# A change to a kernel

A Trainium2 kernel in raw Bass. Each change is traced through the code before it is run; then its result is given, and at the end why.

## The inputs

From the reference program:

~~~python
D_MODEL = 1024
BATCH = 1
SEQ = 256
DEPTH = 1
HEAD_DIM = 64
D_MIX = D_MODEL
MOBA_HEADS = (D_MIX // 2) // HEAD_DIM
NSA_HEADS = (D_MIX // 2) // HEAD_DIM
NSA_KV_GROUPS = 2
MOBA_BLOCK = 256
MOBA_TOPK = 3
MOBA_QCHUNK = 32
NSA_CMP_LEN = 32
NSA_CMP_STRIDE = 16
NSA_CMP_HIDDEN = 256
NSA_SLC_BLOCK = 64
NSA_SLC_TOPN = 16
NSA_WINDOW = 512
NSA_QCHUNK = 64
NSA_N_GATES = 3
REL_BUCKETS = 32
REL_MAX_EXACT = REL_BUCKETS // 2
REL_MAX_DIST = 128
N_BIAS_HEADS = MOBA_HEADS + NSA_HEADS
D_FF = 2816
RMS_EPS = 1e-6
PROJ_SIZES = (MOBA_HEADS * HEAD_DIM,) * 3 + (NSA_HEADS * HEAD_DIM,) + (NSA_KV_GROUPS * HEAD_DIM,) * 6 + (NSA_HEADS * NSA_N_GATES,)
D_IN_PROJ = sum(PROJ_SIZES)
PROJ_SPLITS = tuple(int(s) for s in np.cumsum(PROJ_SIZES)[:-1])
MIX_WIDTH = D_MODEL
PLE_DIM = 256
DA_WIDTH = MIX_WIDTH // 2
DA_HEADS = 4
DA_V_DIM = DA_WIDTH // DA_HEADS
DA_HEAD_DIM = DA_V_DIM // 2
ROT_DIM = DA_HEAD_DIM // 4
ROPE_THETA = 500000.0
Q_BLOCK = 128
HG_HEADS = 4
CHUNK = 64
def setup_inputs(seed=0):
    out = dict(first_inputs(seed))
    for name, value in second_inputs(seed + 1).items():
        if name != "x":
            out[name + "_2"] = value
    return out
def setup_inputs(seed=0):
    import zlib
    import numpy as np
    out = dict(_drawn_inputs(seed))
    spreads = {}
    factors = {'cmp_pos_k': 3.38,
     'lam_q1_2': 6.765,
     'lam_k1_2': 5.739,
     'lam_q2_2': 174.272,
     'hg_lb_gamma_2': 3.766,
     'hg_norm_g_2': 2.847,
     'ffn_conv_b_2': 6.377,
     'norm_ple_g_2': 21.254,
     'lam_k2_2': 64.0,
     'da_subln_g_2': 3.359,
     'norm_ffn_g_2': 2.862}
    for name, (base, spread) in spreads.items():
        noise = np.random.default_rng([zlib.crc32(name.encode()), seed]).standard_normal(out[name].shape)
        drawn = base * np.exp(spread * noise) if base else spread * noise
        out[name] = jnp.asarray(drawn.astype(out[name].dtype))
    for name, factor in factors.items():
        out[name] = (out[name] * factor).astype(out[name].dtype)
    return out
~~~

## The kernel

This version passes the check below. Parts that the changes do not touch are left out, as marked.

~~~python
import math
from contextlib import ExitStack
import numpy as np
import concourse.bass as bass
from concourse import mybir
F32 = mybir.dt.float32
F32R = mybir.dt.float32r
BF16 = mybir.dt.bfloat16
I32 = mybir.dt.int32
ALU = mybir.AluOpType
ACT = mybir.ActivationFunctionType
AX = mybir.AxisListType
P = 128
S = 256
M = S // P
D = 1024
KT = D // P
DFF = 2816
HID = 256
STEPS = DFF // HID
HD = 64
UNIT = 1024
RING = 6
# ... lines 24 to 33 left out
U_KW = U_FFN1 + 6 * STEPS
U_KC = U_KW + 4
U_QB = U_KC + 4
# ... lines 37 to 40 left out
U_VA = U_KA + 4
U_OUT1 = U_VA + 4
U_FFN2 = U_OUT1 + 8
U_IN2 = U_FFN2 + 6 * STEPS
U_OUT2 = U_IN2 + 32
# ... lines 46 to 59 left out
REV = 384
# ... lines 61 to 81 left out
def program(nc, t, out):
    ctx = ExitStack()
    with ctx:
# ... lines 85 to 87 left out
        def sem(name):
            if name not in sems:
                sems[name] = ctx.enter_context(nc.semaphore(name))
            return sems[name]
# ... lines 92 to 98 left out
        hhi = sb("h_hi", 2 * S, F32R)
        hlo = sb("h_lo", 2 * S, F32R)
        sg = sb("sg", 2 * HID)
        hb = sb("hb", M * 2 * HID)
# ... lines 103 to 111 left out
        bank = [ctx.enter_context(nc.psum_tensor(f"bank{i}", [P, 512], F32)) for i in range(8)]
        def av(off, shape, p0=0, np_=P, tensor=arena, row=ARENA):
            n = 1
            for s_ in shape:
                n *= s_
            dims, step = [], n
            for s_ in shape:
                step //= s_
                dims.append([step, s_])
            return bass.AP(tensor=tensor[:].tensor, offset=p0 * row + off, ap=[[row, np_]] + dims)
# ... lines 122 to 151 left out
        VBD = a1.take(512)
        CS = a1.take(240)
        CE = a1.take(240)
        CET = a1.take(256)
# ... lines 156 to 181 left out
        SS, MS, RSTD = 0, 2, 4
        NM, DEN, RC, CF = 8, 160, 208, 256
        GATES = 32
        RST8, LB, OML, LBT, LAM, LAMT = 304, 308, 316, 324, 340, 344
        COS, SIN, TRIG = 352, 368, 384
        DNM, DDEN, DRC, CW = 0, 448, 464, 496
        QSS, QMS, QR = 80, 96, 112
        CMX, CDEN, CRC, CCF = 80, 96, 112, 128
        def sm(off, n=1, p0=0, np_=P):
            return small[p0:p0 + np_, off:off + n]
# ... lines 192 to 199 left out
        def fills_at(s_):
            return s_ < 10 and s_ % 2 == 0
# ... lines 202 to 216 left out
        BLOCK1_COLS = {U_KW: 2560, U_KC: 2048, U_QB: 1536, U_QA: 0, U_KA: 512, U_VA: 1024}
# ... lines 218 to 223 stand in the diff
        def halves_of(tensor, row, off, h):
            return raw_ap(tensor, row, off, [[2 * h, 64 // h], [1, h]])
        def grown(base, pr, h):
            return raw_ap(arena, ARENA, base + pr * 512, [[1024 + h, 2], [2 * h, 256 // h], [1, h]])
        def growth(pr, h, keys):
            tensor, row, off = T_AT[h]
            nb = 1024 // h
            if keys:
# ... lines 232 to 238 stand in the diff
        def _(sp):
# ... lines 240 to 341 left out
        def _(pe):
# ... lines 343 to 348 left out
            def k_unit(slot, j, banks, w=512):
                wh = whi[:, slot * UNIT:(slot + 1) * UNIT].rearrange("p (k n) -> p k n", k=2)
                wl = wlo[:, slot * UNIT:(slot + 1) * UNIT].rearrange("p (k n) -> p k n", k=2)
                for m in range(M):
                    for kk in range(2):
                        k = 2 * j + kk
# ... lines 355 to 361 stand in the diff
                            pe.wait_ge(sem("xlo_done"), ready + 2 * m + j // 2 + 1)
# ... lines 363 to 367 left out
                        for kk in range(2):
                            k = 2 * j + kk
                            last = three(bank[banks[m]][:, 0:w], xT(xhi, k, m), xT(xlo, k, m),
                                         wh[:, kk, 0:w], wl[:, kk, 0:w], k == 0, k == KT - 1)
                        if m == M - 1:
# ... lines 373 to 378 stand in the diff
                wh = whi[:, slot * UNIT:(slot + 1) * UNIT]
                wl = wlo[:, slot * UNIT:(slot + 1) * UNIT]
                for m in range(M):
                    for n in range(2):
                        a = slice(kt * S + m * P, kt * S + (m + 1) * P)
                        c = slice(n * 512, (n + 1) * 512)
                        mm = three(bank[2 + 2 * m + n][:, :], hhi[:, a], hlo[:, a], wh[:, c], wl[:, c],
                                   first, stop)
# ... lines 387 to 397 stand in the diff
                                   wlo[:, o:o + 512], False, b == 1)
                    if ch < 3:
                        mm.then_inc(sem("acc_full"), 1)
                    else:
# ... lines 402 to 408 stand in the diff
                        for m in range(M):
                            src = hb[:, m * 512 + g * HID + kt * P:m * 512 + g * HID + (kt + 1) * P]
                            mm = pe.transpose(bank[6 + g][:, kt * S + m * P:kt * S + (m + 1) * P], src, ident)
                mm.then_inc(sem("t_full"), 1)
            def ffn(f, base, conv=False):
                n0 = STEPS * f
                def gate_up(i):
                    for j in range(4):
                        pe.wait_ge(sem("lo_done"), i * 6 + (base + 4 + j - 6 + 1))
                        if j == 0:
                            pe.wait_ge(sem("h_done"), i * 2 + 2 * n0)
                        k_unit((base + 4 + j) % RING, j, (0, 1))
                        if j == 0:
# ... lines 422 to 446 stand in the diff
                    ready(c)
# ... lines 448 to 454 left out
            def norm_chunk(n, c):
# ... lines 456 to 466 left out
            def kblock(u, banks, w=512, between=None):
                for j in range(4):
                    pe.wait_ge(sem("lo_done"), u + j + 1)
                    k_unit((u + j) % RING, j, banks, w)
                    if between:
                        between(j)
            def tgroup(g, src):
# ... lines 474 to 479 stand in the diff
                mm.then_inc(sem("tg_full"), 1)
# ... lines 481 to 493 left out
            pe.transpose(bank[4][:, 0:8], rows_a[0:8, :], ident[0:8, 0:8]).then_inc(sem("gain0_full"), 1)
# ... lines 495 to 511 stand in the diff
                if not fill:
# ... lines 513 to 516 left out
                if j == 0:
                    free01(3 + b)
# ... lines 519 to 523 left out
            for s_, base in ((0, U_CK), (1, U_CV)):
                pe.wait_ge(sem("z_done"), s_ + 1)
                for j in range(4):
                    u = base + j
                    pe.wait_ge(sem("lo_done"), u + 1)
                    for kk in range(4):
# ... lines 530 to 532 left out
                        last = three(bank[4 + s_][0:30, 0:256], hhi[:, zs], hlo[:, zs],
                                     whi[:, c:c + 256], wlo[:, c:c + 256], k == 0, k == 15)
                    last.then_inc(sem("w_used"), 1)
# ... lines 536 to 560 left out
            pe.wait_ge(sem("tg_done"), 6)
# ... lines 562 to 569 left out
            filler()
            filler()
            pe.wait_ge(sem("ce_done"), 1)
            for m in range(M):
                mm = pe.transpose(bank[6][0:120, m * P:(m + 1) * P], av(CE + m * 120, [120]), ident)
# ... lines 575 to 587 stand in the diff
                    pe.wait_ge(sem("tg_done"), 10)
# ... lines 589 to 627 left out
            def out_proj(base, nxt):
                kblock(base, (2, 4))
                def between(m, j):
# ... lines 631 to 637 stand in the diff
                pe.wait_ge(sem("rot_done") if p >= 4 else sem("pk_done"), 6 * (p - 3) if p >= 4 else 2 * (p + 1))
                if g >= 2:
                    pe.wait_ge(sem(f"t2_done{g % 2}"), g // 2)
                for q in range(2):
                    for m in range(M):
                        src = av(STG2 + STG2_AT[p] * 1024 + m * 512 + (2 * (g % 2) + q) * P, [P])
                        mm = pe.transpose(bank[2 + g % 2][:, q * S + m * P:q * S + (m + 1) * P], src, ident)
                mm.then_inc(sem("t2_full"), 1)
            def level(n):
# ... lines 647 to 652 stand in the diff
                elif L == 1:
                    pe.wait_ge(sem("hq_init"), 1)
                else:
                    pe.wait_ge(sem("grown_dve"), 2 * (L - 2) + pr + 1)
                    if pr == 1:
                        pe.wait_ge(sem("grown_pool"), L - 1)
                if L >= 2:
                    pe.wait_ge(sem("at_done"), 2 * (L - 2) + pr + 1)
# ... lines 661 to 678 left out
                        mm = pe.matmul(b[:, c:c + P], k, q, start=True, stop=True)
# ... lines 680 to 694 stand in the diff
            level(17)
# ... lines 696 to 710 left out
            def da_out(h):
                pe.wait_ge(sem("dw_done"), 2 * h + 2)
                if h == 0:
                    pe.wait_ge(sem("pk_done"), 16)
# ... lines 715 to 742 left out
            norm_turn(0, xg, o_ready2, sem("ot_full"), sem("olo_done"), 4)
# ... lines 744 to 749 stand in the diff
                    mm = pe.transpose(bank[0][:, k * S + m * P:k * S + (m + 1) * P],
# ... lines 751 to 761 left out
        def _(act):
            def split(v):
                if v >= UNITS:
                    return
                slot = v % RING
                act.wait_ge(sem(f"landed{slot}"), 32 * (v // RING + 1))
                if v >= RING:
                    act.wait_ge(sem("w_used"), v - RING + 1)
                act.activation(whi[:, slot * UNIT:(slot + 1) * UNIT], raw[:, slot * UNIT:(slot + 1) * UNIT],
                               ACT.Copy).then_inc(sem("hi_done"), 1)
            def split_step(base, i, j):
# ... lines 773 to 775 left out
                act.wait_ge(sem("w_used"), i * 6 + (v0 - RING + 1))
                act.activation(whi[:, slot * UNIT:(slot + 1) * UNIT], raw[:, slot * UNIT:(slot + 1) * UNIT],
                               ACT.Copy).then_inc(sem("hi_done"), 1)
            def norm_hi(n, chunks=range(4)):
                for c in chunks:
                    act.wait_ge(sem("xg_done"), 4 * n + c + 1)
                    act.activation(chunk_T(xhi, c), chunk_T(xg, c), ACT.Copy).then_inc(sem("xhi_done"), 1)
            def stats(n, src):
                for m in range(M):
                    if 2 * n + m:
                        act.wait_ge(sem("ss_done"), 2 * n + m)
                    act.activation(junk[:, :], src[:, m * D:(m + 1) * D], ACT.Square,
                                   accum_out=sm(SS + m)).then_inc(sem("ss_done"), 1)
                act.wait_ge(sem("ms_done"), 2 * n + 2)
                act.activation(sm(RSTD, 2), sm(MS, 2), ACT.Sqrt).then_inc(sem("rstd_done"), 1)
                act.wait_ge(sem("rstd_done"), n + 1)
# ... lines 792 to 798 stand in the diff
                    for m in range(M):
                        act.activation(sg[:, m * HID:(m + 1) * HID], bank[m][:, 0:HID], ACT.Silu,
                                       scale=sm(RSTD + m)).then_inc(sem("silu_done"), 1)
                def h_hi(i):
                    act.wait_ge(sem("t_full"), i + n0)
                    act.activation(hhi[:, :], bank[6][:, :], ACT.Copy).then_inc(sem("hhi_done"), 1)
                def conv_mid(i):
                    act.wait_ge(sem("t_full"), i + n0)
                    act.wait_ge(sem("cw_done"), i + 0)
                    for b in range(2):
                        act.activation(cv[:, b * S:(b + 1) * S], bank[6][:, b * S:(b + 1) * S], ACT.Identity,
                                       scale=sm(CW + 2 + b), bias=sm(CW + 6 + b)).then_inc(sem("mid_done"), 1)
                def conv_gelu(i):
                    act.wait_ge(sem("taps_done"), i * 4)
                    act.activation(sg[:, :], cv[:, :], ACT.Gelu).then_inc(sem("gelu_done"), 1)
                def conv_hi(i):
                    act.wait_ge(sem("hm_done"), i + 0)
                    act.activation(hhi[:, :], cv[:, :], ACT.Copy).then_inc(sem("hhi_done"), 1)
                def step(i):
# ... lines 818 to 824 left out
                    else:
                        h_hi(i)
                        split_step(base, i, 1)
                        split_step(base, i, 2)
# ... lines 829 to 846 stand in the diff
            for m in range(M):
                act.wait_ge(sem(f"x_in{m}"), 16)
# ... lines 849 to 857 stand in the diff
# ... lines 858 to 862 left out
            def staged(p, u_end, cols=None):
# ... lines 864 to 875 stand in the diff
                    act.activation(av(STG, [6, 2, HD]), dup(b, 0, 6), ACT.Copy, scale=r).then_inc(sem("pj_done"), 1)
                elif p == 7:
                    act.activation(av(VA, [512]), b[:, :], ACT.Copy, scale=r).then_inc(sem("pj_done"), 1)
                else:
                    act.activation(av(STG, [512]), b[:, :], ACT.Copy, scale=r).then_inc(sem("pj_done"), 1)
# ... lines 881 to 887 stand in the diff
                split(u + 3 + RING)
            for s_, u in ((0, U_CK), (1, U_CV)):
                for j in range(4):
                    split(u + j + RING)
                if s_ == 0:
# ... lines 893 to 898 stand in the diff
            def exp(a):
                for m, (lo_, n) in enumerate(((0, P), (P, S))):
# ... lines 901 to 904 left out
                    act.activation(av(EX + o, [n]), av(SC + o, [n]), ACT.Exp, scale=-1.0,
                                   bias=sm(NM + 2 * (a % 2) + m),
                                   accum_out=sm(DEN + 2 * a + m)).then_inc(sem("exp_done"), 1)
            def pt_copy(a):
                act.wait_ge(sem("pt_full"), a + 1)
                if a >= 2:
                    act.wait_ge(sem("pv_full"), a - 1)
                act.activation(av(PT + (a % 2) * REV, [REV]), bank[6 + a % 2][:, 0:REV], ACT.Copy
                               ).then_inc(sem("pt_done"), 1)
            fill = [(b, u + j, j) for b, u in ((5, U_QA), (6, U_KA), (7, U_VA)) for j in range(4)]
            def filler():
                p, u, j = fill.pop(0)
                if j == 3:
                    staged(p, u + 1)
                split(u + RING)
# ... lines 920 to 922 left out
            for ht in range(2):
                act.activation(av(HIDV + 120 * ht, [2, 4, N_CMP]),
                               raw_ap(bank[7], 512, 30 * ht, [[N_CMP, 2], [0, 4], [1, N_CMP]]),
                               ACT.Copy).then_inc(sem("hidv_done"), 1)
            filler()
            filler()
            filler()
# ... lines 930 to 945 stand in the diff
                act.wait_ge(sem("ot_full"), c + 1)
                act.activation(chunk_T(xhi, c), bank4(6 + c % 2), ACT.Copy).then_inc(sem("ohi_done"), 1)
            def out_proj(base, nrm, st):
# ... lines 949 to 958 stand in the diff
            norm_hi(3)
            for b in range(2):
                split(U_FFN2 + 6 * STEPS - 2 + b + RING)
            stats(3, x)
            act.wait_ge(sem("nx_ready"), 16)
            stats(4, x)
            def staged2(p):
                u_end = U_IN2 + 4 * p + 4
                act.wait_ge(sem("w_used"), u_end)
                if STG2_FREE.get(p, 0):
                    act.wait_ge(sem("t2_full"), STG2_FREE[p])
                if p == 7:
                    for m in range(M):
                        act.activation(av(HGS + 512 * m, [512]), bank[m][:, :], ACT.Silu, scale=sm(RSTD + m)
                                       ).then_inc(sem("pk_done"), 1)
                    return
# ... lines 975 to 981 stand in the diff
                act.wait_ge(sem("t2_full"), g + 1)
                act.activation(av(TA + (1024 if fwd else 0) + (g % 2) * 512, [512]), bank[2 + g % 2][:, :],
                               ACT.Sigmoid).then_inc(sem("sig_done"), 1)
                act.activation(av(HK + (0 if fwd else 1024) + (g % 2) * 512, [512]), bank[2 + g % 2][:, :],
                               ACT.Sigmoid, scale=-1.0).then_inc(sem(f"t2_done{g % 2}"), 1)
            for p in range(8):
                for j in range(4):
# ... lines 989 to 996 stand in the diff
# ... lines 997 to 1002 left out
            for h in range(4):
# ... lines 1004 to 1007 left out
                act.activation(av(DWT, [512]), bank[h % 2][:, :], ACT.Copy).then_inc(sem("dwt_done"), 1)
# ... lines 1009 to 1015 left out
            for c in range(4):
                act.wait_ge(sem("ot_full"), 4 + c + 1)
                act.activation(chunk_T(xhi, c), bank4(6 + c % 2), ACT.Copy).then_inc(sem("ohi_done"), 1)
# ... lines 1019 to 1022 left out
            act.activation(hhi[:, :], bank[0][:, :], ACT.Copy).then_inc(sem("phi_done"), 1)
# ... lines 1024 to 1028 left out
            for n in range(2):
                if n == 0:
                    act.wait_ge(sem("w_used"), U_GATE + 4)
                for m in range(M):
                    if n == 1:
                        act.wait_ge(sem("tile0_full") if m == 0 else sem("w_used"), TILE0_ALL if m == 0 else UNITS)
                    act.activation(av(STG2 + 512 * (2 * n + m), [512]), bank[(0, 6)[n] + m][:, :], ACT.Sigmoid,
                                   scale=sm(RSTD + m)).then_inc(sem("gate_done"), 1)
# ... lines 1037 to 1044 left out
        def _(dve):
            def split(v):
                if v >= UNITS:
                    return
                s_ = slice((v % RING) * UNIT, (v % RING + 1) * UNIT)
                dve.wait_ge(sem("hi_done"), v + 1)
                dve.tensor_tensor(wlo[:, s_], raw[:, s_], whi[:, s_].bitcast(F32), ALU.subtract
                                  ).then_inc(sem("lo_done"), 1)
# ... lines 1053 to 1058 left out
            def scaled(n, gain, c):
                dve.wait_ge(sem("nt_full"), 4 * n + c + 1)
                g = cols_a[:, gain + 4 * (c % 2):gain + 4 * (c % 2) + 4].unsqueeze(2).to_broadcast([P, 4, P])
                dve.tensor_tensor(chunk_T(xg, c), bank4(6 + c % 2), g, ALU.mult).then_inc(sem("xg_done"), 1)
            def norm_x(n, gain, update):
# ... lines 1064 to 1067 left out
                scaled(n, gain, 3)
            def out_proj(base, n, gain):
                update = add_proj(base)
                for j in range(4):
                    split(base + j + RING)
                update(0)
                update(1)
# ... lines 1075 to 1086 stand in the diff
                dve.wait_ge(sem("ms_done"), 2 * n + 1)
                dve.reciprocal(sm(MS, 2), sm(MS, 2)).then_inc(sem("ms_done"), 1)
# ... lines 1089 to 1102 stand in the diff
                                                 ALU.mult, ALU.mult).then_inc(sem("h_done"), 1)
                def h_lo(i):
                    dve.wait_ge(sem("hhi_done"), i + n0)
                    dve.tensor_tensor(hlo[:, :], bank[6][:, :], hhi[:, :].bitcast(F32), ALU.subtract
                                      ).then_inc(sem("hlo_done"), 1)
                def conv_weights(i):
                    dve.wait_ge(sem("hlo_done"), i + (n0 - 1))
# ... lines 1110 to 1123 left out
                def conv_mul(i):
                    dve.wait_ge(sem("gelu_done"), i + 0)
                    dve.tensor_tensor(cv[:, :], sg[:, :], bank[7][:, :], ALU.mult).then_inc(sem("hm_done"), 1)
                def conv_lo(i):
                    dve.wait_ge(sem("hhi_done"), i + n0)
                    dve.tensor_tensor(hlo[:, :], cv[:, :], hhi[:, :].bitcast(F32), ALU.subtract
                                      ).then_inc(sem("hlo_done"), 1)
                def step(i):
# ... lines 1132 to 1139 left out
                    else:
                        split_step(base, i, 0)
                        h_lo(i)
                        split_step(base, i, 1)
                        split_step(base, i, 2)
# ... lines 1145 to 1153 stand in the diff
                with dve.Fori(1, STEPS) as i:
                    step(i)
                if conv:
                    conv_weights(STEPS)
# ... lines 1158 to 1165 stand in the diff
                        dve.wait_ge(sem("acc_full"), 3 * f + c + 1)
                    else:
                        dve.wait_ge(sem("w_used"), base + 6 * STEPS)
                    dve.scalar_tensor_tensor(x_chunk(c), bank[2 + c][:, :], half, x_chunk(c), ALU.mult, ALU.add
                                             ).then_inc(sem("nx_ready"), 1)
                return update
            def add_proj(base):
                def update(c):
                    if c == 1:
                        dve.wait_ge(sem("tile0_full"), TILE0_OUT[base])
                    else:
                        dve.wait_ge(sem("w_used"), base + 4 * (c % 2) + 4)
                    dve.tensor_tensor(x_chunk(c), bank[2 + c][:, :], x_chunk(c), ALU.add
                                      ).then_inc(sem("nx_ready"), 1)
# ... lines 1180 to 1205 left out
            def small_values():
# ... lines 1207 to 1226 left out
                dve.tensor_scalar(kk, kk, ROUND, None, ALU.subtract).then_inc(sem("trig"), 1)
# ... lines 1228 to 1238 left out
            def small_values_end():
# ... lines 1240 to 1250 left out
                dve.tensor_tensor(sm(LAM), sm(LAMT + 1), sm(LAMT), ALU.subtract).then_inc(sem("lamt"), 1)
                chain("lamt", 3)
# ... lines 1253 to 1268 stand in the diff
                elif p == 1:
# ... lines 1270 to 1275 left out
            def tg(g):
                dve.wait_ge(sem("tg_full"), g + 1)
                dve.tensor_copy(av(T_DEST[g], [512]), bank[2 + g % 2][:, :]).then_inc(sem("tg_done"), 1)
            def z(s_):
                dve.wait_ge(sem("tg_done"), 2 + s_)
# ... lines 1281 to 1291 left out
            def filler():
                p, u, j = fill.pop(0)
                if j == 3:
                    staged(p, u + 1)
                split(u + RING)
                if p > 5 and j < 2:
                    tg(6 + 2 * (p - 6) + j)
            for j in range(3):
# ... lines 1300 to 1318 stand in the diff
            split(U_QB + 3 + RING)
# ... lines 1320 to 1374 left out
            def o_out(a):
                dve.wait_ge(sem("pv_full"), a + 1)
                b = bank[6 + a % 2]
                if a < 16:
# ... lines 1379 to 1382 left out
                    for m in range(M):
                        o = xg[:, m * D + 512 + h * HD:m * D + 512 + (h + 1) * HD]
                        last = dve.scalar_tensor_tensor(o, b[:, REV + m * HD:REV + (m + 1) * HD],
                                                        sm(CF + 2 * a + m), o, ALU.mult, ALU.add)
                    last.then_inc(sem("o_done"), 1)
# ... lines 1388 to 1394 left out
            filler()
            filler()
# ... lines 1397 to 1399 left out
            dve.tensor_scalar(sm(CDEN, 16), sm(CDEN, 16), 0.5, None, ALU.max).then_inc(sem("cd"), 1)
# ... lines 1401 to 1427 stand in the diff
                    small_values_end()
            for c in range(4):
                dve.wait_ge(sem("ohi_done"), c + 1)
                dve.tensor_tensor(chunk_T(xlo, c), bank4(6 + c % 2), chunk_T(xhi, c).bitcast(F32), ALU.subtract
                                  ).then_inc(sem("olo_done"), 1)
            out_proj(U_OUT1, 2, R_GAIN + 16)
# ... lines 1434 to 1444 left out
            dve.tensor_copy(sm(RST8, 2), sm(RSTD, 2)).then_inc(sem("rst8_done"), 1)
            rstd(4)
            dve.wait_ge(sem("rst8_done"), 1)
            dve.tensor_tensor(sm(RSTD, 2), sm(RSTD, 2), sm(RST8, 2), ALU.mult).then_inc(sem("rst8_done"), 1)
            dve.wait_ge(sem("rst8_done"), 2)
            dve.tensor_scalar(sm(RST8, 2), sm(RSTD, 2), HD ** -0.5, None, ALU.mult).then_inc(sem("rst8_done"), 1)
            def staged2(p):
                if p == 7:
                    return
                dve.wait_ge(sem("w_used"), U_IN2 + 4 * p + 4)
                if STG2_FREE.get(p, 0):
                    dve.wait_ge(sem("t2_full"), STG2_FREE[p])
# ... lines 1457 to 1463 stand in the diff
                o = {0: QT0, 1: QT0 + 512, 6: DQT, 7: DQT + 512, 8: DKT, 9: DKT + 512}[g]
                dve.tensor_copy(av(o, [512]), bank[2 + g % 2][:, :]).then_inc(sem(f"t2_done{g % 2}"), 1)
            def forget(g):
                z = 0 if g < 4 else 1
                dve.wait_ge(sem("sig_done"), g - 1)
                for q in range(2):
                    hd = 2 * (g % 2) + q
                    o = av(TA + (1024 if z == 0 else 0) + hd * S, [S])
                    dve.tensor_scalar(o, o, sm(OML + 4 * z + hd), sm(LB + 4 * z + hd), ALU.mult, ALU.add
                                      ).then_inc(sem("f_done"), 1)
# ... lines 1474 to 1490 left out
            def level(n):
                L, pr = divmod(n, 2)
# ... lines 1493 to 1495 left out
                if 1 <= L <= 7:
# ... lines 1497 to 1500 left out
                    if L >= 2:
                        dve.wait_ge(sem("grown_dve"), 2 * (L - 2) + pr + 1)
# ... lines 1503 to 1518 left out
                else:
                    dve.tensor_copy(raw_ap(arena, ARENA, AT + pr * 1024 + P, [[512, 2], [P, 2], [1, P]]), data
                                    ).then_inc(sem("at_done"), 1)
            for p in range(8):
                for j in range(4):
# ... lines 1524 to 1534 stand in the diff
            level(16)
# ... lines 1536 to 1677 left out
                pool.wait_ge(sem("pk_done"), 2 * (p + 1))
# ... lines 1679 to 1705 left out
                pool.wait_ge(sem("pk_done"), 15 + m)
# ... lines 1707 to 1738 left out
~~~

## The check

Each version is built for the chip and then run in the instruction-level simulator with its race detector on. The run must end, and the outputs must be finite and agree with the reference within bounds. A version can fail by a data race, a semaphore race, a deadlock, NaN or inf, wrong values, a read of memory that it has not written, or a refusal by the build. The simulator fills memory that was never written with NaN and refuses most reads of bytes that still belong to an earlier tile. The race detector takes semaphore waits and drains, with what follows from them, as order. Queue order serves between TensorE's matmuls and transposes, except in the row-tile case below; on another engine it does not order a compute instruction's write after an earlier compute instruction's read, whatever the distance. It also counts as data races, when nothing orders them, two engines on one PSUM bank and 32-partition quadrant, reads included; two matmuls from different row tiles of one tiling mode into one bank and quadrant; and two Pool instructions in which different Q7 cores both read or both write the same 16 partitions, the cores being counted from each operand's start partition. A wait on an engine's compute instruction covers its earlier compute instructions. Most reads of SBUF or PSUM bytes last written under another tensor's name are refused, padding included.

## Change 1, to the kernel above

~~~diff
--- before.py
+++ after.py
@@ -218,6 +218,7 @@
         def x_chunk(c):
             m, n = divmod(c, 2)
             return x[:, m * D + n * 512:m * D + n * 512 + 512]
+        BANKS2 = [(4, 5) if p_ in (1, 3) else (0, 1) for p_ in range(8)]
         T2_FIRST = {0: 0, 1: 2, 2: 4, 4: 6, 5: 8}
         STG2_AT = {0: 0, 1: 1, 2: 0, 4: 1, 5: 0}
         STG2_FREE = {0: 0, 1: 0, 2: 2, 4: 4, 5: 6}
@@ -232,7 +233,7 @@
                 return raw_ap(tensor, row, off + nb + pr * 512 // h + 1, [[-(nb + 1), 2], [2, 256 // h], [0, h]])
             return raw_ap(tensor, row, off + pr * 512 // h + 1, [[nb - 1, 2], [2, 256 // h], [0, h]])
         ROW_LOADS = 11
-        TILE0_OUT, TILE0_ALL = {U_OUT1: 3, U_OUT2: 6}, 8
+        TILE0_FFN, TILE0_OUT, TILE0_ALL = (1, 4, 7), {U_OUT1: 3, U_OUT2: 6}, 8
         NX_BASE = {1: 0, 2: 4, 3: 8, 4: 16, 5: 20}
         block = ctx.enter_context(nc.Block())
         @block.sync
@@ -355,7 +356,7 @@
                         last = three(bank[banks[m]][:, 0:w], xT(xhi, k, m), xT(xlo, k, m),
                                      wh[:, kk, 0:w], wl[:, kk, 0:w], k == 0, k == KT - 1)
                 last.then_inc(sem("w_used"), 1)
-            def tile_passes(u, banks, w=512, ready=None, slots=None, between=None):
+            def tile_passes(u, banks, w=512, ready=None, nrm=None, between=None):
                 for m in range(M):
                     for j in range(4):
                         if ready is not None and j % 2 == 0:
@@ -373,6 +374,8 @@
                             last.then_inc(sem("w_used"), 1)
                         elif j == 3:
                             last.then_inc(sem("tile0_full"), 1)
+                        if nrm is not None and (m, j) == (0, 0):
+                            norm_chunk(nrm, 3)
                         if between:
                             between(m, j)
             def down_unit(slot, kt, first, stop=False):
@@ -387,11 +390,16 @@
                 mm.then_inc(sem("w_used"), 1)
             def down_last(f, base, nxt):
                 u = base + 6 * STEPS - 2
-                pe.wait_ge(sem("hlo_done"), STEPS * (f + 1))
                 pe.wait_ge(sem("lo_done"), u + 2)
+                if f < 2:
+                    pe.wait_ge(sem("hlo_half"), f + 1)
+                else:
+                    pe.wait_ge(sem("hlo_done"), STEPS * (f + 1))
                 for ch in range(4):
                     m, n = divmod(ch, 2)
                     for b in range(2):
+                        if f < 2 and (ch, b) == (0, 1):
+                            pe.wait_ge(sem("hlo_done"), STEPS * (f + 1))
                         o = ((u + b) % RING) * UNIT + n * 512
                         a = slice(b * S + m * P, b * S + (m + 1) * P)
                         mm = three(bank[2 + ch][:, :], hhi[:, a], hlo[:, a], whi[:, o:o + 512],
@@ -402,7 +410,6 @@
                         mm.then_inc(sem("w_used"), 2)
                     if ch >= 1:
                         norm_chunk(nxt, ch - 1)
-                norm_chunk(nxt, 3)
             def turn(f, conv):
                 for g in range(2 if conv else 1):
                     for kt in range(2):
@@ -422,25 +429,27 @@
                             if not (isinstance(i, int) and i == 1 and f == 0):
                                 pe.wait_ge(sem("hlo_done"), i + (n0 - 1))
                             turn(f, conv)
-                def down(i, first=False):
+                def down(i, first=False, last=False):
                     for b in range(2):
                         if b == 0:
                             pe.wait_ge(sem("hlo_done"), i + n0)
                         pe.wait_ge(sem("lo_done"), i * 6 + (base + 4 + 4 + b - 6 + 1))
                         down_unit((base + 8 + b) % RING, b, first and b == 0)
+                        if last and b == 0:
+                            pe.wait_ge(sem("h_done"), 2 * n0 + 2 * STEPS)
+                            turn(f, conv)
                 if f > 0:
                     pe.wait_ge(sem("h_done"), 2 * n0)
-                tile_passes(base, (0, 1), ready=4 * {0: 0, 1: 2, 2: 4}[f])
+                tile_passes(base, (0, 1), ready=(0, 8, 16)[f], nrm=(None, 2, 4)[f])
                 if f == 0:
                     columns()
                 gate_up(1)
                 down(1, first=True)
-                with pe.Fori(2, STEPS) as i:
+                with pe.Fori(2, STEPS - 1) as i:
                     gate_up(i)
                     down(i)
-                pe.wait_ge(sem("h_done"), 2 * n0 + 2 * STEPS)
-                pe.wait_ge(sem("hlo_done"), n0 + STEPS - 1)
-                turn(f, conv)
+                gate_up(STEPS - 1)
+                down(STEPS - 1, last=True)
                 down_last(f, base, (1, 3, 5)[f])
             def norm_turn(nrm, src, ready, full, free, count):
                 for c in range(4):
@@ -474,6 +483,8 @@
                 pe.wait_ge(sem("pj_done"), STG_AFTER[g])
                 if g >= 2:
                     pe.wait_ge(sem("tg_done"), g - 1)
+                if g == 8:
+                    pe.wait_ge(sem("ocmp_done"), 2)
                 for q in range(2):
                     for m in range(M):
                         mm = pe.transpose(bank[2 + g % 2][:, q * S + m * P:q * S + (m + 1) * P], src(m, q), ident)
@@ -495,17 +506,16 @@
             for c in range(4):
                 norm_chunk(0, c)
             ffn(0, U_FFN1)
-            tile_passes(U_KW, (0, 1), 280, ready=4)
+            tile_passes(U_KW, (0, 1), 280, ready=4, nrm=1)
             def stg_tile(m, q):
                 return av(STG + m * 768 + q * P, [P])
             def free01(n):
                 pe.wait_ge(sem("pj_done"), 2 * n)
+            kblock(U_KC, (4, 5), between=lambda j: tgroup(0, stg_tile) if j == 2 else None)
             free01(1)
-            kblock(U_KC, (0, 1), between=lambda j: tgroup(0, stg_tile) if j == 0 else None)
-            free01(2)
             def after_kc(j):
-                if j < 3:
-                    tgroup(1 + j, lambda m, q: stg_tile(m, 2 * j + q))
+                if j >= 1:
+                    tgroup(j, lambda m, q: stg_tile(m, 2 * j - 2 + q))
             kblock(U_QB, (0, 1), between=after_kc)
             fill = list(range(12))
             def filler():
@@ -575,13 +585,12 @@
             mm.then_inc(sem("cmp_full"), 1)
             filler()
             pe.wait_ge(sem("cet_done"), 1)
+            pe.wait_ge(sem("tg_done"), 8)
             for m in range(M):
-                mm = pe.matmul(bank[5 + 2 * m][:, :], av(CET + m * P, [P], 0, 120), av(VBD, [512], 0, 120),
+                mm = pe.matmul(bank[2 + m][:, :], av(CET + m * P, [P], 0, 120), av(VBD, [512], 0, 120),
                                start=True, stop=True)
             mm.then_inc(sem("cmp_full"), 1)
             def scores(a):
-                if a == 0:
-                    pe.wait_ge(sem("ocmp_done"), 2)
                 if a >= 2:
                     pe.wait_ge(sem("ttr_done"), 2 * (a - 1))
                 if a == 16:
@@ -631,7 +640,6 @@
                     if (m, j) in ((0, 2), (1, 0), (1, 1)):
                         norm_chunk(nxt, {(0, 2): 0, (1, 0): 1, (1, 1): 2}[m, j])
                 tile_passes(base + 4, (3, 5), between=between)
-                norm_chunk(nxt, 3)
             out_proj(U_OUT1, 2)
             ffn(1, U_FFN2)
             def tgroup2(g, p):
@@ -647,6 +655,8 @@
                 L, pr = divmod(n, 2)
                 b = bank[4 + 2 * (L % 2) + pr]
                 if L == 0:
+                    if pr == 0:
+                        pe.wait_ge(sem("pk_done"), 8)
                     pe.wait_ge(sem("ksum_done"), 1)
                     pe.wait_ge(sem("t2_done0"), 1)
                     pe.wait_ge(sem("t2_done1"), 1)
@@ -680,15 +690,16 @@
                 mm.then_inc(sem("lv_full"), 1)
             for p in range(8):
                 if p == 0:
-                    tile_passes(U_IN2, (0, 1), ready=12)
+                    tile_passes(U_IN2, (0, 1), ready=12, nrm=3)
                     continue
-                pe.wait_ge(sem("pk_done"), 2 * p)
+                if p >= 2:
+                    pe.wait_ge(sem("pk_done"), 2 * (p if p >= 5 else p - 1))
                 for j in range(4):
                     u = U_IN2 + 4 * p + j
                     pe.wait_ge(sem("lo_done"), u + 1)
-                    k_unit(u % RING, j, (0, 1))
-                    if j < 2 and p - 1 in T2_FIRST:
-                        tgroup2(T2_FIRST[p - 1] + j, p - 1)
+                    k_unit(u % RING, j, BANKS2[p])
+                    if j >= 2 and p - 1 in T2_FIRST:
+                        tgroup2(T2_FIRST[p - 1] + j - 2, p - 1)
                     if p >= 4:
                         level(4 * (p - 4) + j)
             level(16)
@@ -744,6 +755,7 @@
             pe.wait_ge(sem("olo_done"), 8)
             out_proj(U_OUT2, 4)
             ffn(2, U_FFN3, conv=True)
+            norm_chunk(5, 3)
             pe.wait_ge(sem("p_in"), 16 * M)
             for k in range(2):
                 for m in range(M):
@@ -792,7 +804,7 @@
             def ffn(f, base, nrm, conv=False):
                 n0 = STEPS * f
                 def halves(i):
-                    act.wait_ge(sem("w_used"), i * 6 + (base + 2) if not isinstance(i, int) else 6 * i + base + (4 if i == 0 else 2))
+                    act.wait_ge(sem("w_used"), i * 6 + (base + 2))
                     if conv:
                         act.activation(hb[:, 0:512], bank[0][:, :], ACT.Copy, scale=sm(RSTD)).then_inc(sem("h_done"), 1)
                         return
@@ -829,18 +841,32 @@
                     halves(i)
                     for j in range(3, 6):
                         split_step(base, i, j)
+                act.wait_ge(sem("tile0_full"), TILE0_FFN[f])
+                if conv:
+                    act.activation(hb[:, 0:512], bank[0][:, :], ACT.Copy, scale=sm(RSTD)).then_inc(sem("h_done"), 1)
+                else:
+                    act.activation(sg[:, 0:HID], bank[0][:, 0:HID], ACT.Silu, scale=sm(RSTD)).then_inc(sem("silu_done"), 1)
                 for j in range(3):
                     split(base + j + RING)
-                halves(0)
+                if not conv:
+                    act.wait_ge(sem("w_used"), base + 4)
+                    act.activation(sg[:, HID:2 * HID], bank[1][:, 0:HID], ACT.Silu,
+                                   scale=sm(RSTD + 1)).then_inc(sem("silu_done"), 1)
                 split(base + 3 + RING)
                 with act.Fori(1, STEPS) as i:
                     step(i)
                 if conv:
                     conv_mid(STEPS)
                     conv_gelu(STEPS)
+                    act.wait_ge(sem("w_used"), base + 6 * STEPS - 2)
                     conv_hi(STEPS)
-                else:
-                    h_hi(STEPS)
+                    return
+                act.wait_ge(sem("t_full"), n0 + STEPS)
+                for kt in range(2):
+                    if kt:
+                        act.wait_ge(sem("w_used"), base + 6 * STEPS - 2)
+                    act.activation(hhi[:, kt * S:(kt + 1) * S], bank[6][:, kt * S:(kt + 1) * S], ACT.Copy
+                                   ).then_inc(sem("hhi_done" if kt else "hhi_half"), 1)
             norm_hi(0)
             for v in range(RING):
                 split(v)
@@ -849,9 +875,9 @@
             stats(0, x)
             ffn(0, U_FFN1, 0)
             norm_hi(1)
+            stats(1, x)
             for b in range(2):
                 split(U_FFN1 + 6 * STEPS - 2 + b + RING)
-            stats(1, x)
             def small_functions():
                 act.wait_ge(sem("pre_exp"), 1)
                 act.activation(sm(LBT, 16), sm(LBT, 16), ACT.Exp).then_inc(sem("exp_pre"), 1)
@@ -864,12 +890,10 @@
                 if STG_FREE.get(p, 0):
                     act.wait_ge(sem("tg_full"), STG_FREE[p])
                 act.wait_ge(sem("w_used"), u_end)
-                r, b = sm(RSTD), bank[0]
+                r, b = sm(RSTD), bank[4 if p == 1 else 0]
                 if p == 0:
                     act.activation(av(VW, [P]), b[:, 128:256], ACT.Copy, scale=r)
-                    for m in range(M):
-                        act.activation(sm(GATES + 24 * m, 24), bank[m][:, 256:280], ACT.Sigmoid,
-                                       scale=sm(RSTD + m)).then_inc(sem("gates_done"), 1)
+                    act.activation(sm(GATES, 24), b[:, 256:280], ACT.Copy, scale=r).then_inc(sem("gates_raw"), 1)
                     act.activation(av(STG, [2, 2, HD]), dup(b, 0, 2), ACT.Copy, scale=r).then_inc(sem("pj_done"), 1)
                 elif p == 1:
                     act.activation(av(VS, [P]), b[:, 384:512], ACT.Copy, scale=r)
@@ -881,7 +905,7 @@
             for p, u in ((0, U_KW), (1, U_KC), (2, U_QB)):
                 for j in range(3):
                     split(u + j + RING)
-                    if p == 2 and j == 1:
+                    if p == 2 and j == 2:
                         act.wait_ge(sem("zf_done"), 2)
                         act.activation(hhi[:, 0:480], av(Z, [480]), ACT.Copy).then_inc(sem("zhi_done"), 1)
                 staged(p, u + 4)
@@ -893,6 +917,8 @@
                     act.wait_ge(sem("zf_done"), 4)
                     act.wait_ge(sem("w_used"), U_CV)
                     act.activation(hhi[:, 0:480], av(Z + 480, [480]), ACT.Copy).then_inc(sem("zhi_done"), 1)
+                    act.wait_ge(sem("gates_raw"), 2)
+                    act.activation(sm(GATES, 48), sm(GATES, 48), ACT.Sigmoid).then_inc(sem("gates_done"), 1)
                 act.wait_ge(sem("w_used"), u + 4)
                 act.activation(av(EX + 256 * s_, [256], 0, 30), bank[4 + s_][0:30, 0:256], ACT.Silu
                                ).then_inc(sem("hid_done"), 1)
@@ -930,16 +956,16 @@
             act.wait_ge(sem("cs_done"), 1)
             act.activation(av(CE, [240]), av(CS, [240]), ACT.Exp, scale=HD ** -0.5).then_inc(sem("ce_done"), 1)
             filler()
-            filler()
             act.wait_ge(sem("cmp_full"), 4)
             act.activation(av(CET, [S], 0, 120), bank[6][0:120, 0:S], ACT.Copy).then_inc(sem("cet_done"), 1)
+            filler()
             for s_ in range(24 + 1):
                 if s_ < 24:
                     exp(s_)
+                if 1 <= s_:
+                    pt_copy(s_ - 1)
                 if fills_at(s_):
                     filler()
-                if 1 <= s_:
-                    pt_copy(s_ - 1)
                 if s_ == 17:
                     small_functions()
             for c in range(4):
@@ -949,10 +975,12 @@
                 for j in range(4):
                     split(base + j + RING)
                 norm_hi(nrm, (0, 1))
-                for j in range(4, 7):
+                split(base + 4 + RING)
+                norm_hi(nrm, (2,))
+                split(base + 5 + RING)
+                norm_hi(nrm, (3,))
+                for j in (6, 7):
                     split(base + j + RING)
-                norm_hi(nrm, (2, 3))
-                split(base + 7 + RING)
                 stats(st, x)
             out_proj(U_OUT1, 2, 2)
             ffn(1, U_FFN2, 2)
@@ -975,7 +1003,7 @@
                 o = {3: HV, 6: DV}[p] if p in (3, 6) else STG2 + 1024 * STG2_AT[p]
                 if p in (0, 4):
                     act.wait_ge(sem("rst8_done"), 2 if p == 0 else 3)
-                act.activation(av(o, [512]), bank[0][:, :], ACT.Copy, scale=sm(RST8 if p == 4 else RSTD)
+                act.activation(av(o, [512]), bank[BANKS2[p][0]][:, :], ACT.Copy, scale=sm(RST8 if p == 4 else RSTD)
                                ).then_inc(sem("pk_done"), 1)
             def sigmoids(g):
                 fwd = g < 4
@@ -989,8 +1017,8 @@
                     if j == 3:
                         staged2(p)
                     split(U_IN2 + 4 * p + j + RING)
-                    if j < 2 and p in (2, 3):
-                        sigmoids(2 * (p - 1) + j)
+                    if j >= 2 and p in (2, 3):
+                        sigmoids(2 * (p - 1) + j - 2)
             def da_exp(h):
                 for i in range(2):
                     act.wait_ge(sem("dnm_done"), 2 * h + i + 1)
@@ -1075,12 +1103,13 @@
                 scaled(n, gain, 0)
                 update(2)
                 scaled(n, gain, 1)
-                for j in range(4, 7):
+                split(base + 4 + RING)
+                scaled(n, gain, 2)
+                split(base + 5 + RING)
+                update(3)
+                scaled(n, gain, 3)
+                for j in (6, 7):
                     split(base + j + RING)
-                update(3)
-                scaled(n, gain, 2)
-                scaled(n, gain, 3)
-                split(base + 7 + RING)
             def rstd(n):
                 dve.wait_ge(sem("ss_done"), 2 * n + 2)
                 dve.tensor_scalar(sm(MS, 2), sm(SS, 2), 1.0 / D, EPS, ALU.mult, ALU.add).then_inc(sem("ms_done"), 1)
@@ -1089,14 +1118,13 @@
                 dve.wait_ge(sem("rstd_done"), n + 1)
             def ffn(f, base, nrm, conv=False):
                 n0 = STEPS * f
-                def halves(i):
+                def halves(i, tiles=range(M)):
                     if conv:
-                        dve.wait_ge(sem("w_used"), i * 6 + (base + 2) if not isinstance(i, int)
-                                    else 6 * i + base + (4 if i == 0 else 2))
+                        dve.wait_ge(sem("w_used"), base + 4 if isinstance(i, int) else i * 6 + (base + 2))
                         dve.tensor_scalar(hb[:, 512:1024], bank[1][:, :], sm(RSTD + 1), None, ALU.mult
                                           ).then_inc(sem("h_done"), 1)
                         return
-                    for m in range(M):
+                    for m in tiles:
                         dve.wait_ge(sem("silu_done"), i * 2 + (2 * n0 + m + 1))
                         dve.scalar_tensor_tensor(hb[:, m * 512:m * 512 + HID], bank[m][:, HID:2 * HID],
                                                  sm(RSTD + m), sg[:, m * HID:(m + 1) * HID],
@@ -1145,9 +1173,11 @@
                     halves(i)
                     for j in range(3, 6):
                         split_step(base, i, j)
+                if not conv:
+                    halves(0, (0,))
                 for j in range(3):
                     split(base + j + RING)
-                halves(0)
+                halves(0, (1,))
                 split(base + 3 + RING)
                 if f == 0:
                     columns()
@@ -1158,8 +1188,12 @@
                     conv_taps(STEPS)
                     conv_mul(STEPS)
                     conv_lo(STEPS)
-                else:
-                    h_lo(STEPS)
+                    return
+                for kt in range(2):
+                    dve.wait_ge(sem("hhi_done" if kt else "hhi_half"), n0 + STEPS if kt else f + 1)
+                    dve.tensor_tensor(hlo[:, kt * S:(kt + 1) * S], bank[6][:, kt * S:(kt + 1) * S],
+                                      hhi[:, kt * S:(kt + 1) * S].bitcast(F32), ALU.subtract
+                                      ).then_inc(sem("hlo_done" if kt else "hlo_half"), 1)
             def add_ffn(f, base, half=0.5):
                 def update(c):
                     if c < 3:
@@ -1253,16 +1287,16 @@
                 dve.tensor_scalar(sm(LAM), sm(LAM), LAMBDA_INIT, None, ALU.subtract).then_inc(sem("lam_done"), 1)
             ffn(0, U_FFN1, 0)
             norm_x(1, R_GAIN + 8, add_ffn(0, U_FFN1))
+            rstd(1)
             for b in range(2):
                 split(U_FFN1 + 6 * STEPS - 2 + b + RING)
-            rstd(1)
             def staged(p, u_end):
                 if STG_FREE.get(p, 0):
                     dve.wait_ge(sem("tg_full"), STG_FREE[p])
                 dve.wait_ge(sem("w_used"), u_end)
-                r, b = sm(RSTD + 1), bank[1]
+                r, b = sm(RSTD + 1), bank[5 if p == 1 else 1]
                 if p == 0:
-                    dve.wait_ge(sem("gates_done"), 2)
+                    dve.tensor_scalar(sm(GATES + 24, 24), b[:, 256:280], r, None, ALU.mult).then_inc(sem("gates_raw"), 1)
                     dve.tensor_scalar(av(VW + P, [P]), b[:, 128:256], r, None, ALU.mult)
                     dve.tensor_scalar(av(STG + 768, [2, 2, HD]), dup(b, 0, 2), r, None, ALU.mult
                                       ).then_inc(sem("pj_done"), 1)
@@ -1300,19 +1334,18 @@
                 split(U_KW + j + RING)
             staged(0, U_KW + 4)
             split(U_KW + 3 + RING)
-            split(U_KC + RING)
+            for j in range(3):
+                split(U_KC + j + RING)
             tg(0)
-            split(U_KC + 1 + RING)
-            split(U_KC + 2 + RING)
             staged(1, U_KC + 4)
             split(U_KC + 3 + RING)
             split(U_QB + RING)
+            split(U_QB + 1 + RING)
             tg(1)
             z(0)
-            split(U_QB + 1 + RING)
+            split(U_QB + 2 + RING)
             tg(2)
             z_lo(0)
-            split(U_QB + 2 + RING)
             tg(3)
             z(1)
             staged(2, U_QB + 4)
@@ -1401,27 +1434,27 @@
             dve.wait_ge(sem("cd"), 2)
             dve.reciprocal(sm(CRC, 16), sm(CDEN, 16)).then_inc(sem("cd"), 1)
             dve.wait_ge(sem("cd"), 3)
-            dve.wait_ge(sem("gates_done"), 2)
+            dve.wait_ge(sem("gates_done"), 1)
             dve.tensor_tensor(sm(CCF, 16), sm(CRC, 16), raw_ap(small, 512, GATES, [[3, 16]]), ALU.mult
                               ).then_inc(sem("cd"), 1)
             dve.wait_ge(sem("cd"), 4)
-            filler()
             dve.wait_ge(sem("cmp_full"), 5)
             for m in range(M):
                 dve.tensor_tensor(raw_ap(xg, 2 * D, m * D + 512, [[HD, 8], [1, HD]]),
-                                  bank[5 + 2 * m][:, :].rearrange("p (h d) -> p h d", h=8),
+                                  bank[2 + m][:, :].rearrange("p (h d) -> p h d", h=8),
                                   raw_ap(small, 512, CCF + 8 * m, [[1, 8], [0, HD]]), ALU.mult
                                   ).then_inc(sem("ocmp_done"), 1)
+            filler()
             dve.wait_ge(sem("ocmp_done"), 2)
             for s_ in range(24 + 2):
                 if s_ < 24:
                     ttr(s_)
-                if fills_at(s_):
-                    filler()
                 if 1 <= s_ <= 24:
                     coef(s_ - 1)
                 if s_ >= 2:
                     o_out(s_ - 2)
+                if fills_at(s_):
+                    filler()
                 if s_ == 16:
                     small_values()
                 if s_ == 18:
@@ -1457,7 +1490,7 @@
                 o = {3: HV, 6: DV}[p] + 512 if p in (3, 6) else STG2 + 1024 * STG2_AT[p] + 512
                 if p == 4:
                     dve.wait_ge(sem("rst8_done"), 3)
-                dve.tensor_scalar(av(o, [512]), bank[1][:, :], sm(RST8 + 1 if p == 4 else RSTD + 1), None, ALU.mult
+                dve.tensor_scalar(av(o, [512]), bank[BANKS2[p][1]][:, :], sm(RST8 + 1 if p == 4 else RSTD + 1), None, ALU.mult
                                   ).then_inc(sem("pk_done"), 1)
             def turned2(g):
                 dve.wait_ge(sem("t2_full"), g + 1)
@@ -1524,11 +1557,11 @@
                     if j == 3:
                         staged2(p)
                     split(U_IN2 + 4 * p + j + RING)
-                    if j < 2 and p in (1, 5, 6):
-                        turned2(T2_FIRST[p - 1] + j)
-                    if j < 2 and p in (2, 3):
-                        forget(2 * (p - 1) + j)
-                    if (p, j) == (3, 2):
+                    if j >= 2 and p in (1, 5, 6):
+                        turned2(T2_FIRST[p - 1] + j - 2)
+                    if j >= 2 and p in (2, 3):
+                        forget(2 * (p - 1) + j - 2)
+                    if (p, j) == (3, 3):
                         hg_prepare()
                     if p >= 4:
                         level(4 * (p - 4) + j)
~~~

### Trace

1. Hunks in order.
 - `BANKS2` puts IN2 blocks p=1 and 3 on banks 4,5.
 - `TILE0_FFN` is added.
 - `tile_passes` loses `slots` and gains `nrm`, running `norm_chunk(nrm, 3)` after (0,0).
 - `down_last` waits on `hlo_half` first.
 - The last `turn` moves into `down(STEPS - 1)`.
 - `tgroup` 8 waits on `ocmp_done`.
 - U_KC moves to banks 4,5, and its turns come later.
 - The compressed output moves to banks 2,3.
 - `level(0)` waits for `pk_done` 8.
 - Tile 0 of the first FFN step is read early on ACT and DVE.
 - The last h split (hhi, hlo from bank 6) goes by halves, with `hhi_half` and `hlo_half`.
 - The gates become raw copies plus one in-place Sigmoid.
 - Splits, stats, fillers and turns are reordered on ACT and DVE.

2. `tile0_full` values. Increments come at `elif j == 3` for m=0: FFN1 1, U_KW 2, OUT1 3, FFN2 4, IN2 5, OUT2 6, FFN3 7, gate 8. `(1, 4, 7)` matches these. ACT then reads bank 0 while PE writes bank 1, and DVE's bank 0 read waits for `silu_done` 2·n0+1, so the two readers are ordered.

3. Can the deferred `norm_chunk(nrm, 3)` lock up? In OUT1, `update(3)` waits for `w_used` base+8, and PE then needs `lo_done` for U_FFN2+0, which is unit base+2+RING. That unit is split in the first loop of four. Chunk 0's xlo comes from `norm_hi(nrm, (0, 1))`, which precedes the later splits on ACT. For (0,2), unit base+4+RING needs `w_used` base+5, given by m=1, j=0. No cycle. Chunk 3's xlo is first needed at m=1, j=2, after the transpose.

4. Last FFN step on PE. `Fori(2, STEPS - 1)` ends at i=9 for STEPS=11, and i=10 follows by hand. `down(10, last=True)` waits `hlo_done` n0+10 at b=0, the same count that the removed wait before `turn` had. `h_done` 2·n0+22 comes from `halves(10)`, which needs `w_used` base+62, met by `gate_up(10)`. ACT's `split_step` j=5 needs base+64, which PE gives after the turn without needing ACT. No lock.

5. SBUF halves of hhi. Does ACT overwrite a half that PE still reads? The kt=0 half was read by the b=0 unit, issued before `turn`, whose `t_full` ACT awaits. The kt=1 half is guarded by `act.wait_ge(sem("w_used"), base + 6 * STEPS - 2)`, that is base+64, which the b=1 unit brings. hlo follows through `hhi_half` and `hhi_done`. SBUF is closed.

6. PSUM of the same code. ACT runs `act.activation(hhi[:, kt * S:(kt + 1) * S], bank[6][:, kt * S:(kt + 1) * S], ACT.Copy` for kt=0, increments `hhi_half`, waits for `w_used`, then reads `bank[6][:, 256:512]` and increments `hhi_done`. DVE waits `hhi_half` f+1 and then reads `bank[6][:, 0:256]` in its `tensor_tensor` subtract.
 What orders DVE's kt=0 read against ACT's kt=1 read? ACT's only further wait is `w_used` 64 (f=0), a PE count reached after the b=1 down unit, which waits on nothing that DVE does after `hhi_half`. DVE's kt=0 read waits for ACT's first copy only. Neither direction has an edge.

7. Are these the same physical bank? `bank` tensors are `[P, 512]` F32, 2 KiB per partition, so columns 0:256 and 256:512 share one bank in all four quadrants. The Trainium skill's PSUM page says that ScalarE and VectorE touching one bank and quadrant together raise `PSUM_COLLISION`, reads against reads and disjoint columns included. The replaced code had one whole-bank ACT copy, then `h_lo` after `hhi_done`, so its readers were ordered. Here the pair is unordered for f=0 and again for f=1. In the conv pass, `conv_hi` reads cv and returns before this loop.

8. Could the detector see an order through `hlo_half`? Only PE's `down_last` waits on it, and that is no input to ACT's second copy. The conflict stands on every schedule as an unordered pair.

9. Remaining places. U_KC on banks 4,5: `tgroup(0)` at j=2 awaits staged sources before U_KC completes; `STG_AFTER` is left out. With its value for g=0 being 2, p=1 cannot supply those counts. `BANKS2`: `tgroup2` at j=2 waits `pk_done` 2, 4, 6 before that block's own end, so p=2, 3, 4 start with their banks read. `level(0)` waits for 8 before writing bank 4.

10. Compressed output in banks 2,3: PE waits `tg_done` 8 first, and `tgroup` 8 waits `ocmp_done` 2. The removed wait in `scores(0)` guarded banks 5 and 7, which the output no longer uses. Some fillers sit in left-out lines, so their exact number is not checked.

11. Gates: DVE's `gates_raw` copy reads bank 1 and ACT's reads bank 0. Sigmoid waits for 2, and the printed reader waits `gates_done` 1. Closed on the printed lines.

12. Weighing. Counts, bank moves and deferred turns hold on the printed lines. The split last step leaves ACT's second read of bank 6 unordered with DVE's first read of it, already in FFN1. The forecast is a data race reported as a PSUM bank conflict.

Verdict before the run: it fails with a data race (chance of passing: 4 in 100).

### Result

The version failed with a data race.

~~~text
PsumBankConflict: PSUM bank conflict (core 0): DVE READ(bank6) and the earlier Activation READ(bank6) both use PSUM bank 6, partitions 0-31, and nothing orders them: the earlier instruction is Activation instruction #111 and engine DVE is only synchronized with Activation instructions through #110.
Prior Instruction I-3958 : ACT Activation wait:S[w_used]>=64 out=[dt.float32r@h_hi_set+256:[[512, 128], [1, 256]]] in=[dt.float32@bank6_set+256:[[512, 128], [1, 256]], 0, 1, 0] func=ActivationFunctionType.Copy  update:S[hhi_done]++1
Current Instruction I-4914 : DVE TensorTensor wait:S[hhi_half]>=1 out=[dt.float32r@h_lo_set:[[512, 128], [1, 256]]] in=[dt.float32@bank6_set:[[512, 128], [1, 256]], dt.float32@h_hi_set:[[512, 128], [1, 256]]] op=AluOpType.subtract  update:S[hlo_half]++1
~~~

## Trying a fix

Step 6 found this: I-3958 is ACT's kt=1 copy behind `w_used` 64, I-4914 DVE's kt=0 subtract behind `hhi_half` 1. The second copy must wait for `hlo_half` f+1. Dropping the halves would undo the change. FFN2 shares the code and the cure.

~~~diff
--- before.py
+++ after.py
@@ -865,4 +865,5 @@
                 for kt in range(2):
                     if kt:
+                        act.wait_ge(sem("hlo_half"), f + 1)
                         act.wait_ge(sem("w_used"), base + 6 * STEPS - 2)
                     act.activation(hhi[:, kt * S:(kt + 1) * S], bank[6][:, kt * S:(kt + 1) * S], ACT.Copy
~~~

Bank 6 is then read in turn: ACT, DVE, ACT, DVE. `hlo_half` rises once in each of FFN1 and FFN2, so f+1 fits, and DVE's first half needs only `hhi_half`, already raised, so no cycle arises. PE's early half stays early. The remaining risk is a second fault hidden behind this one, likely around the fillers, `STG_AFTER` or other left-out lines; the printed bank moves and counts appear sound. Chance of passing: 77 in 100.

The patched version passed the check.

The run confirms that the conflict on bank 6 is gone and that no other fault shows in the simulator; the patched version was not run on a chip. The added `hlo_half` wait cures the fault in FFN1 and FFN2. It gives up only the overlap of ACT's second copy with DVE's first subtract, which shared the bank. The halves, and PE's early start on `hlo_half`, stay. No other hunk was tested alone.

## Why change 1 failed

The rule that decides the case is the Trainium skill's PSUM page: ScalarE and VectorE may not touch one bank and 32-partition quadrant together, reads and disjoint columns included. In the passing kernel one ACT copy of the whole bank raised `hhi_done`, and `h_lo` waited for it. By that page a chip is harmed when the reads overlap: `PSUM_COLLISION`, status 1004 and mostly wrong data for colliding readers (not run).

The trace in hindsight. Step 6 decided it, by asking what orders DVE's kt=0 read against ACT's kt=1 read; step 7 put both in one bank. Both steps hold. The failing run stopped in FFN1, so it did not show the FFN2 instance, but the same lines produce it and the added wait covers it through `f + 1`. Step 4's count for `split_step` rested on left-out lines, and step 9 left the `STG_AFTER` value for g=0 open. The patched version's pass settles, for the simulator, the doubts about the deferred `norm_chunk`, the bank moves, the fillers and the gates in steps 3 and 9 to 11.

To carry over. When a PSUM bank handed whole from ScalarE to VectorE is split into column halves, check that each engine's read of one half is ordered against the other engine's read of the other half, because a bank and quadrant conflict ignores columns and includes reads.
